# Transformer block: softmax attention, two recurrent mixers and a feed-forward layer

A Trainium2 kernel in Tile, and a series of changes to it. Each change is traced through the code, then its result is given.

The kernel normalises the input, projects it in `z_groups` into DRAM scratch tensors, runs three mixers, and ends with the output projection and a feed-forward layer. The projections, the attention scores and values and the feed-forward layer split each float32 operand into a high and a low part and sum three products in PSUM. `attention` is a generator: for each head `att_prep` loads the operands and computes row maxima into `QB[66:67]`, `att_scores` forms the exponentials, and `att_values`, two steps behind, accumulates the output. `mixers` runs `phase_b` and `phase_c` block by block, and its yields are interleaved with those of other generators. Tile pools give each tag a fixed number of buffers, and Tile derives its waits for the tiles from the order in which the code reads and writes them.

## The inputs

The reference program's inputs, by name, type and shape:

~~~text
x: float32 [1, 2048, 1024]
lb_logits: float32 [1, 256]
norm_mix_g: float32 [1, 1024]
w_in: float32 [1, 1024, 3600]
b_in: float32 [1, 3600]
a_q_g: float32 [1, 64]
a_k_g: float32 [1, 64]
b_conv_w: float32 [1, 4, 512]
out_g: float32 [1, 1024]
w_out: float32 [1, 1024, 1024]
norm_ffn_g: float32 [1, 1024]
w_up: float32 [1, 1024, 5632]
ffn_conv_w: float32 [1, 3, 5632]
ffn_conv_b: float32 [1, 5632]
w_down: float32 [1, 2816, 1024]
~~~

## The kernel

This version passes the check below. Parts that the changes do not touch are left out, as marked.

~~~python
from contextlib import ExitStack
import numpy as np
import concourse.bass as bass
import concourse.tile as tile
from concourse import mybir
from concourse._compat import with_exitstack
F32 = mybir.dt.float32
F32R = mybir.dt.float32r
BF16 = mybir.dt.bfloat16
U8 = mybir.dt.uint8
I32 = mybir.dt.int32
AF = mybir.ActivationFunctionType
ALU = mybir.AluOpType
AX = mybir.AxisListType
PSUM = bass.MemoryType.PSUM
DRAM = bass.MemoryType.DRAM
P = 128
T = 2048
D = 1024
DT = D // P
HD = 64
AH = 8
BH = 4
CH = 4
DFF = 2816
NP = DFF // P
BLK = 512
NBLK = T // BLK
HALF = 1024
EPS = 1e-6
NEG = -1e30
SB, PVB, PFB, SKEW, VB = 2, 1, 4, 2, 2
RZ, RA = 1.8, 2
LEAD0, LEAD = 6, 20
OFF_AQ, OFF_AK, OFF_AV, OFF_AF = 0, 512, 1024, 1536
OFF_BQK, OFF_BV, OFF_BI, OFF_BF, OFF_BO = 1544, 2056, 2312, 2316, 2320
OFF_CQ, OFF_CF, OFF_CI, OFF_CG = 2576, 2832, 3088, 3344
def shape_consts():
    i = np.arange(P)
    ident = np.eye(P, dtype=np.float32)
    mnat = np.where(i[None, :] > i[:, None], np.float32(NEG), np.float32(0)).astype(np.float32)
    mtr = np.where(i[None, :] < i[:, None], np.float32(NEG), np.float32(0)).astype(np.float32)
    s, t = i[:, None], i[None, :]
    masks = []
    h = 1
    while h < P:
        masks.append((s // (2 * h) == t // (2 * h)) & ((s // h) % 2 == 0) & ((t // h) % 2 == 1))
        h *= 2
    cmask = np.stack(masks, 0).astype(np.float32)
# ... lines 50 to 54 left out
    return {
        "ident": ident,
        "mnat": mnat,
        "mtr": mtr,
        "cmask": cmask,
# ... lines 60 to 62 left out
class K:
    def __init__(self, ctx, tc, a, out):
        self.ctx, self.tc, self.nc, self.a, self.out = ctx, tc, tc.nc, a, out
        self.n = 0
    def nm(self, s):
        self.n += 1
        return f"{s}_{self.n}"
    def t(self, pool, shape, dt=F32, tag=None, bufs=None):
        kw = {} if bufs is None else {"bufs": bufs}
        return pool.tile(list(shape), dt, tag=tag, name=self.nm(tag), **kw)
def rms_scale(k, pool, out, ss, n, epsf, tag):
# ... lines 74 to 83 left out
    for _ in range(3):
        nc.vector.tensor_tensor(u, out, out, op=ALU.mult)
        nc.vector.tensor_tensor(u, u, h, op=ALU.mult)
        nc.vector.scalar_tensor_tensor(out, u, 1.5, out, op0=ALU.add, op1=ALU.mult)
def norm_to_T(k, pool, psum, ptag, x, gb, hi, lo, tok, xn=None):
    nc = k.nc
    ss = k.t(pool, [P, 1], tag="nss")
# ... lines 91 to 99 left out
    for q in range(2):
        ps = k.t(psum, [P, 4, P], tag=ptag, bufs=2)
        for j in range(4):
            dt = 4 * q + j
            nc.tensor.transpose(ps[:, j, :], xn[:, dt * P : (dt + 1) * P], k.ident)
        h = hi[:, 4 * q : 4 * q + 4, tok : tok + P]
        nc.scalar.activation(h, ps, AF.Copy)
        nc.vector.tensor_tensor(lo[:, 4 * q : 4 * q + 4, tok : tok + P], ps, h.bitcast(F32), op=ALU.subtract)
def load_split(k, wp, src, tag="w", n=2):
    nc = k.nc
    width = src.shape[1]
    hi = k.t(wp, [P, DT, width], F32R, tag=tag + "hi")
    lo = k.t(wp, [P, DT, width], F32R, tag=tag + "lo")
    for q in range(0, DT, n):
        raw = k.t(wp, [P, n, width], tag=tag + "raw")
        nc.sync.dma_start(raw, src[q * P : (q + n) * P, :].rearrange("(dt p) c -> p dt c", p=P))
        h = hi[:, q : q + n, :]
        nc.scalar.activation(h, raw, AF.Copy)
        nc.gpsimd.tensor_tensor(lo[:, q : q + n, :], raw, h.bitcast(F32), op=ALU.subtract)
    return hi, lo
def mm3(nc, out, lhs, rhs, n, lsl, rsl):
    for i in range(n):
        for j, (a, b) in enumerate(((0, 0), (0, 1), (1, 0))):
            nc.tensor.matmul(out, lsl(lhs[a], i), rsl(rhs[b], i), start=(i == 0 and j == 0), stop=(i == n - 1 and j == 2))
def z_norm(k, hf, pz, wp, psum, spare=()):
    hts = []
    for b in range(2):
        hi = k.t(pz, [P, DT, BLK], F32R, tag="hhi")
        lo = k.t(pz, [P, DT, BLK], F32R, tag="hlo")
        for tt in range(4):
            t0 = hf * HALF + b * BLK + tt * P
            xp, tag, bufs = ((wp, "wraw", 2), *spare)[(4 * b + tt) % (1 + len(spare))]
            x = k.t(xp, [P, D], tag=tag, bufs=bufs)
            k.nc.sync.dma_start(x, k.a["x"][0, t0 : t0 + P, :])
            norm_to_T(k, pz, psum, "t", x, k.gmix, hi, lo, tt * P, xn=x)
        hts.append((hi, lo))
    return hts
def z_groups(k, hf, hts, pz, wp, psum):
    nc = k.nc
    w_in, b_in = k.a["w_in"][0], k.a["b_in"][0]
    def nat_mm(ps, w, b, tt):
        mm3(nc, ps, hts[b], w, DT, lambda x, i: x[:, i, tt * P : (tt + 1) * P], lambda x, i: x[:, i, :])
    def ct_group(off, dst, r0, c):
        w = load_split(k, wp, w_in[:, off : off + 256], n=4)
        for b in range(2):
            for ct in range(2):
                ps = k.t(psum, [P, BLK], tag="w")
                mm3(nc, ps, w, hts[b], DT, lambda x, i: x[:, i, ct * P : (ct + 1) * P], lambda x, i: x[:, i, :])
                st = k.t(pz, [P, BLK], tag="z", bufs=3)
                nc.scalar.activation(st, ps, AF.Identity, bias=k.col[:, c + ct : c + ct + 1])
                t0 = hf * HALF + b * BLK
                nc.sync.dma_start(dst[r0 + ct * P : r0 + (ct + 1) * P, t0 : t0 + BLK], st)
                yield ct == 1
    def nat_group(off, kind, g):
        gated = len(kind) == 2
        width = 264 if gated else 256
        w = load_split(k, wp, w_in[:, off : off + width], n=4)
        bias = k.t(pz, [P, width], tag="bias")
        nc.sync.dma_start(bias, b_in[off : off + width].unsqueeze(0).broadcast_to([P, width]))
        for b in range(2):
            if gated:
                pg = k.t(pz, [P, 4, 36], tag="pg")
                nc.gpsimd.memset(pg, 0.0)
            for tp in range(2):
                t0 = hf * HALF + b * BLK + tp * 2 * P
                z = k.t(pz, [P, 2, 256], tag="z", bufs=3)
                if gated:
                    for i in range(2):
                        ps = k.t(psum, [P, width], tag="w")
                        nat_mm(ps, w, b, 2 * tp + i)
                        nc.vector.tensor_tensor(z[:, i, :], ps[:, 0:256], bias[:, 0:256], op=ALU.add)
                        pgi = pg[:, 2 * tp + i, :]
                        if kind == "va":
                            nc.vector.tensor_tensor(pgi[:, 0:8], ps[:, 256:264], bias[:, 256:264], op=ALU.add)
                        else:
                            nc.vector.tensor_tensor(
                                pgi.rearrange("p (a c) -> p a c", c=4)[:, 0:9:8, :],
                                ps[:, 256:264].rearrange("p (a c) -> p a c", c=4),
                                bias[:, 256:264].rearrange("p (a c) -> p a c", c=4),
                                op=ALU.add,
                            )
                        if i == 0:
                            yield False
                else:
                    ps = k.t(psum, [P, 2, 256], tag="w")
                    for i in range(2):
                        nat_mm(ps[:, i, :], w, b, 2 * tp + i)
                    nc.vector.tensor_tensor(z, ps, bias.unsqueeze(1).broadcast_to([P, 2, 256]), op=ALU.add)
                if kind[0] == "n":
                    nc.sync.dma_start(
                        k.s_n[t0 : t0 + 2 * P, g * 256 : (g + 1) * 256].rearrange("(tt p) c -> p tt c", p=P), z
                    )
                elif kind[0] == "v":
                    z4 = z.rearrange("p tt (h d) -> p tt h d", d=HD)
                    for tt in range(2):
                        v = k.t(pz, [P, 4, 130], F32R, tag="h", bufs=3)
                        nc.gpsimd.memset(v[:, :, 64:65].bitcast(F32), 1.0)
                        nc.gpsimd.memset(v[:, :, 129:130].bitcast(F32), 0.0)
                        nc.scalar.activation(v[:, :, 0:64], z4[:, tt], AF.Copy)
                        nc.gpsimd.tensor_tensor(
                            v[:, :, 65:129], z4[:, tt], v[:, :, 0:64].bitcast(F32), op=ALU.subtract
                        )
                        nc.sync.dma_start(
                            k.s_v[t0 + tt * P : t0 + (tt + 1) * P, 4 * g : 4 * g + 4, :], v.bitcast(F32)
                        )
                else:
                    qk_norm_T(k, pz, psum, z, kind, g, t0)
                if gated and tp == 1:
                    pr = k.t(psum, [36, BLK], tag="t", bufs=2)
                    for tt in range(4):
                        nc.tensor.transpose(pr[:, tt * P : (tt + 1) * P], pg[:, tt, :], k.ident)
                    (gates_a if kind == "va" else gates_b)(k, pz, pr, hf * 2 + b)
                yield tp == 1
    groups = [
        nat_group(OFF_BV, "nb", 0),
        nat_group(OFF_BO, "n", 1),
        nat_group(OFF_CI, "n", 2),
        nat_group(OFF_CG, "n", 3),
        ct_group(OFF_BQK, k.s_bqk, 0, 0),
        ct_group(OFF_BQK + 256, k.s_bqk, 256, 2),
        ct_group(OFF_CQ, k.s_c, 0, 4),
        ct_group(OFF_CQ + 256, k.s_c, 256, 6),
        nat_group(OFF_AK, "k", 0),
        nat_group(OFF_AK + 256, "k", 1),
        nat_group(OFF_AQ, "q", 0),
        nat_group(OFF_AQ + 256, "q", 1),
        nat_group(OFF_AV, "v", 0),
        nat_group(OFF_AV + 256, "va", 1),
    ]
    n = len(groups)
    order = [0, 1, 0, 1] + [i for i in range(2, n - 2) for _ in range(2)] + [n - 2, n - 1, n - 2, n - 1]
    for i in order:
        for end in groups[i]:
            yield
            if end:
                break
def qk_norm_T(k, pz, psum, z, kind, g, t0):
    nc = k.nc
    hi = k.t(pz, [P, 2, 2 * P], F32R, tag="h", bufs=3)
    sq = hi.bitcast(F32).rearrange("p c (a d) -> p (c a) d", d=HD)
    z8 = z.rearrange("p tt (h d) -> p (tt h) d", d=HD)
    nc.scalar.activation(sq, z8, AF.Square)
    ss = k.t(pz, [P, 8], tag="ss")
    nc.vector.tensor_reduce(ss, sq, axis=AX.X, op=ALU.add)
    rstd = k.t(pz, [P, 8], tag="rstd")
    rms_scale(k, pz, rstd, ss, HD, 1.0, "h")
    nc.gpsimd.tensor_tensor(z8, z8, rstd.unsqueeze(2).broadcast_to([P, 8, HD]), op=ALU.mult)
    gcol = k.gq if kind == "q" else k.gk
    dhi, dlo = (k.s_qh, k.s_ql) if kind == "q" else (k.s_kh, k.s_kl)
    ps = k.t(psum, [P, 2, 2 * P], tag="t", bufs=2)
    for c in range(2):
        for tt in range(2):
            nc.tensor.transpose(
                ps[:, c, tt * P : (tt + 1) * P],
                z[:, tt, c * P : (c + 1) * P],
                k.ident,
            )
    lo = k.t(pz, [P, 2, 2 * P], F32R, tag="l", bufs=2)
    nc.scalar.activation(hi, ps, AF.Copy, scale=gcol)
    nc.vector.scalar_tensor_tensor(lo, ps, gcol, hi.bitcast(F32), op0=ALU.mult, op1=ALU.subtract)
    for dst, src in ((dhi, hi), (dlo, lo)):
        nc.sync.dma_start(
            dst[g * 256 : (g + 1) * 256, t0 : t0 + 2 * P].rearrange("(c p) t -> p c t", p=P), src.bitcast(F32)
        )
def log_sigmoid(k, lf, z):
    nc = k.nc
    n = z.shape[0]
    nc.vector.scalar_tensor_tensor(lf, z, -1.0, z, op0=ALU.mult, op1=ALU.max)
    nc.scalar.activation(lf, lf, AF.Tanh, scale=0.5)
    nc.scalar.activation(lf, lf, AF.Ln, scale=0.5, bias=k.half[0:n])
    nc.vector.scalar_tensor_tensor(lf, z, 0.0, lf, op0=ALU.min, op1=ALU.add)
def gates_a(k, pz, pr, blk):
    nc = k.nc
    A = slice(0, AH)
    def g(n, dt=F32):
        return k.t(pz, [P, BLK], dt, tag=f"g{n}", bufs=1)
# ... lines 276 to 285 left out
def gates_b(k, pz, pr, blk):
    nc = k.nc
    G, F = slice(0, 4), slice(32, 36)
    def g(n, dt=F32):
        return k.t(pz, [P, BLK], dt, tag=f"g{n}", bufs=1)
    def ch4(x):
        return x.rearrange("p (c l) -> p c l", l=P)
# ... lines 293 to 325 left out
def phase_b(k, blk, pb, psum):
# ... lines 327 to 371 left out
    for c in range(4):
# ... lines 373 to 413 left out
        for j in range(2):
            pu = k.t(psum, [P, 2, 65], tag="b")
            nc.tensor.matmul(
                pu.rearrange("p a d -> p (a d)"),
                kw[:, 2 * j : 2 * j + 2, :].rearrange("p a d -> p (a d)"),
                v1[:, c, 2 * j : 2 * j + 2, :].rearrange("p a d -> p (a d)"),
                start=True,
                stop=True,
            )
            for i in range(2):
                r = slice(i * HD, (i + 1) * HD)
                nc.vector.scalar_tensor_tensor(
                    k.bstate[r, j, :], k.bstate[r, j, :], dec[r, j, c : c + 1], pu[r, i, :], op0=ALU.mult, op1=ALU.add
                )
    yield
    nd16 = nd.rearrange("p c h d -> p (c h) d")
    den = k.t(pb, [P, 16], tag="b_den")
    nc.vector.scalar_tensor_tensor(den, nd16[:, :, 64], -1.0, nd16[:, :, 64], op0=ALU.mult, op1=ALU.max)
    nc.vector.tensor_tensor(
        den.rearrange("p (c h) -> p c h", h=4), den.rearrange("p (c h) -> p c h", h=4), cols[:, :, 3, :], op=ALU.max
    )
    r = k.t(pb, [P, 16], tag="b_r")
    nc.vector.reciprocal(r, den)
    gate = k.t(pb, [P, 4, 256], tag="p4", bufs=2)
    nc.sync.dma_start(gate, k.s_n[t0 : t0 + BLK, 256:512].rearrange("(tt p) c -> p tt c", p=P))
    nc.scalar.activation(gate, gate, AF.Tanh, scale=0.5)
    nc.vector.scalar_tensor_tensor(
        gate, gate, 1.0, k.gbc[:, 0:256].unsqueeze(1).broadcast_to([P, 4, 256]), op0=ALU.add, op1=ALU.mult
    )
    num = nd16[:, :, 0:64]
    finish_heads(k, pb, num, r, gate, 1.0, t0, 512)
def finish_heads(k, pb, num, r, gate, epsf, t0, col):
    nc = k.nc
    sq = k.t(pb, [P, 16, HD], tag="p4", bufs=2)
    nc.scalar.activation(sq, num, AF.Square)
    ss = k.t(pb, [P, 16], tag="f_ss")
    nc.vector.tensor_reduce(ss, sq, axis=AX.X, op=ALU.add)
    if r is not None:
        nc.vector.tensor_tensor(ss, ss, r, op=ALU.mult)
        nc.vector.tensor_tensor(ss, ss, r, op=ALU.mult)
    s = k.t(pb, [P, 16], tag="f_s")
    rms_scale(k, pb, s, ss, HD, epsf, "f")
    if r is not None:
        nc.vector.tensor_tensor(s, s, r, op=ALU.mult)
    nc.vector.tensor_tensor(sq, num, s.unsqueeze(2).broadcast_to([P, 16, HD]), op=ALU.mult)
    nc.gpsimd.tensor_tensor(sq, sq, gate.rearrange("p c (h d) -> p (c h) d", d=HD), op=ALU.mult)
    nc.sync.dma_start(
        k.s_y[t0 // BLK][:, col : col + 256].rearrange("(tt p) c -> p tt c", p=P),
        sq.rearrange("p (c h) d -> p c (h d)", h=4),
    )
def phase_c(k, blk, pb, psum):
    nc = k.nc
    t0 = blk * BLK
    v = k.t(pb, [P, 4, 256], tag="v", bufs=VB)
    nc.sync.dma_start(v, k.s_n[t0 : t0 + BLK, 512:768].rearrange("(tt p) c -> p tt c", p=P))
    oc = k.t(pb, [P, 4, 2, 2, HD], tag="nd")
    for j in range(2):
        zq = k.t(pb, [P, BLK], tag="ld", bufs=2)
        nc.sync.dma_start(zq, k.s_c[j * P : (j + 1) * P, t0 : t0 + BLK])
        th = k.t(pb, [P, BLK], tag="ld", bufs=2)
        nc.sync.dma_start(th, k.s_c[256 + j * P : 256 + (j + 1) * P, t0 : t0 + BLK])
        nc.scalar.activation(th, th, AF.Tanh, scale=0.5)
        kk = k.t(pb, [P, BLK], tag="c", bufs=4)
# ... lines 477 to 487 left out
        def level(lv):
            for i in range(2):
                r = slice(i * HD, (i + 1) * HD)
                ps = k.t(psum, [P, 4, P], tag="b")
                for c in range(4):
                    cs = slice(c * P, (c + 1) * P)
                    nc.tensor.matmul(ps[:, c, :], kk[r, cs], q[r, cs], start=True, stop=True)
                if lv < 0:
                    nc.vector.tensor_tensor(att[i], ps, k.cdiag.unsqueeze(1).broadcast_to([P, 4, P]), op=ALU.mult)
                else:
                    nc.vector.copy_predicated(att[i], k.cmask[:, lv, :].unsqueeze(1).broadcast_to([P, 4, P]), ps)
        level(-1)
        yield
        nc.vector.tensor_tensor(q, q, tot, op=ALU.mult)
        h, lv = 1, 0
        while h < P:
            level(lv)
            yield
            nb = BLK // (2 * h)
            t2 = tot.rearrange("p (n two) -> p n two", two=2)
# ... lines 508 to 520 left out
        for c in range(4):
# ... lines 522 to 532 left out
            pk = k.t(psum, [P, P], tag="b")
            nc.tensor.transpose(pk, kk[:, cs], k.ident)
            kn = k.t(pb, [P, P], tag="c_kn")
            nc.scalar.activation(kn, pk, AF.Copy)
            pu = k.t(psum, [P, P], tag="b")
            nc.tensor.matmul(pu, kn, v[:, c, j * P : (j + 1) * P], start=True, stop=True)
            for i in range(2):
                r = slice(i * HD, (i + 1) * HD)
                nc.vector.scalar_tensor_tensor(
                    k.cstate[r, j, :],
# ... lines 543 to 549 left out
    for c in range(0, 4, 2):
        gz = k.t(pb, [P, 2, 256], tag="ld", bufs=2)
        gc = gate[:, c : c + 2, :]
        nc.sync.dma_start(gz, k.s_n[t0 + c * P : t0 + (c + 2) * P, 768:1024].rearrange("(tt p) c -> p tt c", p=P))
        nc.scalar.activation(gc, gz, AF.Tanh, scale=0.5)
        nc.vector.scalar_tensor_tensor(gc, gc, 1.0, gz, op0=ALU.add, op1=ALU.mult)
    nc.gpsimd.tensor_tensor(gate, gate, k.gbc[:, 256:512].unsqueeze(1).broadcast_to([P, 4, 256]), op=ALU.mult)
    finish_heads(k, pb, oc.rearrange("p c j i d -> p (c j i) d"), None, gate, 4.0, t0, 768)
def att_prep(k, h, pa, psum, st):
    nc = k.nc
    r = slice(h * HD, (h + 1) * HD)
    QA, KA, QB, KB = (k.t(pa, [P, T], F32R, tag=t) for t in ("QA", "KA", "QB", "KB"))
    V = k.t(pa, [P, 16, 130], F32R, tag="V")
    st.update(QA=QA, KA=KA, QB=QB, KB=KB, V=V, h=h, o=None)
    def ld(dst, src):
        nc.sync.dma_start(dst.bitcast(F32), src)
    ld(QB[0:64], k.s_qh[r])
    ld(KB[0:64], k.s_kh[r])
    ld(QB[64:66], k.s_one[0:2])
    ld(KB[64:66], k.s_fc[h])
    ld(KB[66:67], k.s_one[2:3])
    ld(QA[0:64], k.s_qh[r])
    ld(QA[64:128], k.s_ql[r])
    ld(KA[0:64], k.s_kl[r])
    ld(KA[64:128], k.s_kh[r])
    ld(V, k.s_v[:, h, :].rearrange("(jt p) c -> p jt c", p=P))
    for qb in range(4):
        mx = k.t(pa, [P, 4, 4], tag="mx")
        if qb < 3:
            nc.vector.memset(mx, NEG)
        for i in range(4):
            q0 = qb * BLK + i * P
            for kb in range(qb + 1):
                last = kb == qb
                n = P * (i + 1) if last else BLK
                nn = max(n, 256)
                ps = k.t(psum, [P, BLK], tag="m", bufs=2)
                nc.tensor.matmul(
                    ps[:, 0:nn], QB[0:66, q0 : q0 + P], KB[0:66, kb * BLK : kb * BLK + nn], start=True, stop=not last
                )
                if last:
                    nc.tensor.matmul(ps[:, n - P : n], k.identb, k.mnat, start=False, stop=True)
                nc.vector.tensor_reduce(mx[:, i, kb : kb + 1], ps[:, 0:n], axis=AX.X, op=ALU.max)
                if i < 3 or not last:
                    yield
        m4 = k.t(pa, [P, 4], tag="m4")
        nc.vector.tensor_reduce(m4, mx, axis=AX.X, op=ALU.max)
        pm = k.t(psum, [4, P], tag="m", bufs=2)
        nc.tensor.transpose(pm, m4, k.ident)
        mr = k.t(pa, [4, P], F32R, tag="mr")
        nc.vector.tensor_copy(mr, pm)
        nc.sync.dma_start(
            QB[66:67, qb * BLK : (qb + 1) * BLK].bitcast(F32).rearrange("o (i q) -> o i q", q=P), mr.bitcast(F32)
        )
        yield
def att_scores(k, st, pa, psum, qb, j):
    nc = k.nc
    QA, KA, QB, KB = (st[x] for x in ("QA", "KA", "QB", "KB"))
    js = slice(j * P, (j + 1) * P)
    d = max(j - 4 * qb, 0)
    c0 = min(d * P, 256)
    q0 = d * P
    qs = slice(qb * BLK + c0, (qb + 1) * BLK)
    ps = k.t(psum, [P, BLK], tag="s", bufs=SB)
    nc.tensor.matmul(ps[:, c0:], KB[0:67, js], QB[0:67, qs], start=True, stop=False)
    nc.tensor.matmul(ps[:, c0:], KA[:, js], QA[:, qs], start=False, stop=j < 4 * qb)
    if j >= 4 * qb:
        nc.tensor.matmul(ps[:, q0 : q0 + P], k.identb, k.mtr, start=False, stop=d < 3)
        if d == 3:
            nc.tensor.matmul(ps[:, c0:q0], k.identb, k.allneg, start=False, stop=True)
    pf = k.t(pa, [P, BLK], tag="pf", bufs=PFB)
    nc.scalar.activation(pf[:, c0:], ps[:, c0:], AF.Exp)
    ph = k.t(pa, [P, BLK], F32R, tag="ph", bufs=PFB)
    if j % 2:
        nc.vector.tensor_copy(ph[:, c0:], pf[:, c0:])
    else:
        nc.scalar.activation(ph[:, c0:], pf[:, c0:], AF.Copy)
    pl = k.t(pa, [P, BLK], F32R, tag="pl", bufs=PFB)
    eng = nc.vector if j % 3 == 2 else nc.gpsimd
    eng.tensor_tensor(pl[:, c0:], pf[:, c0:], ph[:, c0:].bitcast(F32), op=ALU.subtract)
    return c0, ph, pl
def att_values(k, st, pa, psum, qb, j, c0, ph, pl):
    nc = k.nc
    V = st["V"]
    if j == 0:
        st["po"] = k.t(psum, [65, BLK], tag="pv", bufs=PVB)
        if qb == 0:
            st["o"] = k.t(pa, [P, 16, 65], tag="ao")
    po, o = st["po"], st["o"]
    nj = 4 * qb + 4
    nc.tensor.matmul(po[:, c0:], V[:, j, 0:65], ph[:, c0:], start=j == 0, stop=False)
    nc.tensor.matmul(po[0:64, c0:], V[:, j, 65:129], ph[:, c0:], start=False, stop=False)
    nc.tensor.matmul(po[:, c0:], V[:, j, 0:65], pl[:, c0:], start=False, stop=j == nj - 1)
    if j < nj - 1:
        return
    oT = k.t(pa, [65, BLK], tag="oT", bufs=1)
    nc.scalar.activation(oT, po, AF.Copy)
    pt = k.t(psum, [P, 4, 65], tag="m", bufs=2)
    for tt in range(4):
        nc.tensor.transpose(pt[:, tt, :], oT[:, tt * P : (tt + 1) * P], k.ident[0:65, 0:65])
    nc.vector.tensor_copy(o[:, 4 * qb : 4 * qb + 4, :], pt)
    if st["h"] == AH - 1:
        att_finish(k, st["h"], pa, o, 4 * qb, 4)
    elif qb == 3:
        att_finish(k, st["h"], pa, o, 0, 16)
def att_finish(k, h, pa, o, t0, n):
    nc = k.nc
    o = o[:, t0 : t0 + n, :]
    r = slice(h * HD, (h + 1) * HD)
    num = o[:, :, 0:64]
    rl = k.t(pa, [P, n], tag="rl")
    nc.vector.reciprocal(rl, o[:, :, 64])
    sq = k.t(pa, [P, n, HD], tag="asq", bufs=1)
    nc.scalar.activation(sq, num, AF.Square)
    ss = k.t(pa, [P, n], tag="ass")
    nc.vector.tensor_reduce(ss, sq, axis=AX.X, op=ALU.add)
    nc.vector.tensor_tensor(ss, ss, rl, op=ALU.mult)
    nc.vector.tensor_tensor(ss, ss, rl, op=ALU.mult)
    s = k.t(pa, [P, n], tag="as")
    rms_scale(k, pa, s, ss, HD, 1.0, "a")
    nc.vector.tensor_tensor(s, s, rl, op=ALU.mult)
    nc.vector.tensor_tensor(sq, num, s.unsqueeze(2).broadcast_to([P, n, HD]), op=ALU.mult)
    nc.gpsimd.tensor_tensor(sq, sq, k.ga[:, r].unsqueeze(1).broadcast_to([P, n, HD]), op=ALU.mult)
    for i in range(0, n, 4):
        nc.sync.dma_start(
            k.s_y[(t0 + i) // 4][:, h * HD : (h + 1) * HD].rearrange("(tt p) d -> p tt d", p=P), sq[:, i : i + 4, :]
        )
def attention(k, pa, psum):
    sts = [{} for _ in range(AH)]
    def preps():
        for h in range(AH):
            yield from att_prep(k, h, pa, psum, sts[h])
    prep = preps()
    for _ in range(LEAD0):
        next(prep)
        yield
    lead, pend = LEAD0, []
    for st in sts:
        for qb in range(4):
            for j in range(4 * qb + 4):
                pend.append((st, pa, psum, qb, j, *att_scores(k, st, pa, psum, qb, j)))
                if len(pend) > SKEW:
                    att_values(k, *pend.pop(0))
                for _ in range(2 if lead < LEAD else 1):
                    next(prep, None)
                    lead += 1
                lead -= 1
                yield
    for x in pend:
        att_values(k, *x)
    yield
def w_out_load(k, pw):
    nc = k.nc
    whi = k.t(pw, [P, DT, D], F32R, tag="wohi")
    wlo = k.t(pw, [P, DT, D], F32R, tag="wolo")
    for ct in range(DT):
        raw = k.t(pw, [P, D], tag="woraw")
        nc.sync.dma_start(raw, k.a["w_out"][0, ct * P : (ct + 1) * P, :])
        nc.scalar.activation(whi[:, ct, :], raw, AF.Copy)
        nc.gpsimd.tensor_tensor(wlo[:, ct, :], raw, whi[:, ct, :].bitcast(F32), op=ALU.subtract)
    return whi, wlo
def phase_out(k, w, po, psum):
    nc, a = k.nc, k.a
    order = list(range(8, 16)) + list(range(8))
    def load(i):
        y = k.t(po, [P, D], tag="yin")
        nc.sync.dma_start(y, k.s_y[i // 4][i % 4 * P : (i % 4 + 1) * P, :])
        nc.sync.dma_start(k.x2[:, i % 8, :], a["x"][0, i * P : (i + 1) * P, :])
        yh = k.t(po, [P, DT, P], F32R, tag="yh")
        yl = k.t(po, [P, DT, P], F32R, tag="yl")
        for q in range(2):
            ps = k.t(psum, [P, 4, P], tag="ty")
            for j in range(4):
                ct = 4 * q + j
                nc.tensor.transpose(ps[:, j, :], y[:, ct * P : (ct + 1) * P], k.ident)
            qs = slice(4 * q, 4 * q + 4)
            nc.scalar.activation(yh[:, qs, :], ps, AF.Copy)
            nc.vector.tensor_tensor(yl[:, qs, :], ps, yh[:, qs, :].bitcast(F32), op=ALU.subtract)
        return yh, yl
    def norm(i):
        j = i % 8
        norm_to_T(k, po, psum, "tn", k.x2[:, j, :], k.gffn, k.h2hi, k.h2lo, j * P)
        if i >= 8:
            ts = slice(j * P, (j + 1) * P)
            nc.sync.dma_start(k.s_x2[ts, :], k.x2[:, j, :])
            nc.sync.dma_start(k.s_hh[:, :, ts], k.h2hi[:, :, ts].bitcast(F32))
            nc.sync.dma_start(k.s_hl[:, :, ts], k.h2lo[:, :, ts].bitcast(F32))
    y = load(order[0])
    for n, i in enumerate(order):
        ynext = load(order[n + 1]) if n + 1 < len(order) else None
        x2 = k.x2[:, i % 8, :]
        for m in range(2):
            ps = k.t(psum, [P, BLK], tag="w", bufs=4)
            ns = slice(m * BLK, (m + 1) * BLK)
            mm3(nc, ps, y, w, DT, lambda v, c: v[:, c, :], lambda v, c: v[:, c, ns])
            nc.vector.tensor_tensor(x2[:, ns], ps, x2[:, ns], op=ALU.add)
        if n > 0:
            norm(order[n - 1])
        y = ynext
    norm(order[-1])
def ffn_half(k, hf, wp, gp, psum):
    nc, a = k.nc, k.a
    w_up, w_down = a["w_up"][0], a["w_down"][0]
    GRP = 2
    def up_tile(ct):
        w = load_split(k, wp, w_up[:, ct * P : (ct + 1) * P], tag="u", n=4)
        ps = k.t(psum, [P, HALF], tag="u")
        for n in range(2):
            ns = slice(n * BLK, (n + 1) * BLK)
            for dt in range(DT):
                for j, (x, y) in enumerate(((w[0], k.h2hi), (w[0], k.h2lo), (w[1], k.h2hi))):
                    nc.tensor.matmul(
                        ps[:, ns], x[:, dt, :], y[:, dt, ns], start=(dt == 0 and j == 0), stop=(dt == DT - 1 and j == 2)
                    )
        def cw(j):
            return k.fcol[:, j, ct : ct + 1]
# ... lines 766 to 776 left out
    def pair(p):
# ... lines 778 to 791 left out
        return gh, gl, dh, dl
    def down(group, last):
        for i in range(8):
            ts = slice(i * P, (i + 1) * P)
# ... lines 796 to 803 left out
            nc.vector.tensor_tensor(k.x2[:, i, :], k.x2[:, i, :], ps, op=ALU.add)
            if last:
                t0 = hf * HALF + i * P
                nc.sync.dma_start(k.out[0, t0 : t0 + P, :], k.x2[:, i, :])
    pend, group = None, []
    for p in range(NP):
        group.append(pair(p))
        if pend is not None:
            down(pend, False)
            pend = None
        if len(group) == GRP:
            pend, group = group, []
    down(pend, True)
def tile_trunk(tc, a, out, stop=None):
    with ExitStack() as ctx:
        _trunk(ctx, tc, a, out, stop)
def merge(main, side, rate):
    due = 0.0
    for _ in main:
        due += rate
        while due >= 1.0:
            due -= 1.0
            if next(side, side) is side:
                break
def _trunk(ctx, tc, a, out, stop):
    nc = tc.nc
    k = K(ctx, tc, a, out)
    def pool(stack, name, bufs, **kw):
        if kw.get("space") is not DRAM:
            kw["reuse_waits"] = "tile"
        return stack.enter_context(tc.tile_pool(name=name, bufs=bufs, **kw))
    dp = pool(ctx, "scratch", 1, space=DRAM)
    for name, shape in (
        ("s_qh", [512, T]),
        ("s_ql", [512, T]),
        ("s_kh", [512, T]),
        ("s_kl", [512, T]),
        ("s_v", [T, AH, 130]),
        ("s_fc", [AH, 2, T]),
        ("s_bqk", [512, T]),
        ("s_c", [512, T]),
        ("s_n", [T, 1024]),
        ("s_rows", [NBLK, P, BLK]),
        ("s_x2", [HALF, 1024]),
        ("s_hh", [P, DT, HALF]),
        ("s_hl", [P, DT, HALF]),
        ("s_one", [3, T]),
    ):
        setattr(k, name, dp.tile(shape, F32, tag=name, name=name))
    k.s_y = [dp.tile([BLK, 1024], F32, tag=f"s_y{b}", name=f"s_y{b}") for b in range(NBLK)]
    cp = pool(ctx, "const", 1)
    k.ident = cp.tile([P, P], F32, tag="ident", name="ident")
    nc.sync.dma_start(k.ident, a["ident"])
    k.halo = cp.tile([P, 2 * NP, 2], F32, tag="halo", name="halo")
    k.fcol = cp.tile([P, 4, 2 * NP], F32, tag="fcol", name="fcol")
    with ExitStack() as mix:
        cm = pool(mix, "cmix", 1)
        def mconst(name, shape, dt=F32, src=None):
            t = cm.tile(list(shape), dt, tag=name, name=name)
            if src is not None:
                nc.gpsimd.dma_start(t, src)
            return t
# ... lines 866 to 868 left out
        with ExitStack() as zs:
# ... lines 870 to 872 left out
            k.gmix = pz.tile([P, D], F32, tag="gmix", name="gmix", bufs=1)
# ... lines 874 to 880 left out
        with ExitStack() as at:
            pa = pool(at, "att", 2)
            psa = pool(at, "psa", SB, space=PSUM)
            k.ga = pa.tile([P, 512], F32, tag="ga", name="ga", bufs=1)
            nc.sync.dma_start(k.ga, a["out_g"][0:1, 0:512].broadcast_to([P, 512]))
            att = attention(k, pa, psa)
            for n, _ in enumerate(mixers(k, (2, 3), pb, psb)):
                for _ in range(RA):
                    next(att, None)
            bc.close()
            wo = ExitStack()
# ... lines 892 to 895 left out
    k.gffn = fx.tile([P, D], F32, tag="gffn", name="gffn")
    nc.sync.dma_start(k.gffn, a["norm_ffn_g"][0:1, :].broadcast_to([P, D]))
    k.x2 = fx.tile([P, 8, D], F32, tag="x2", name="x2")
    k.h2hi = fx.tile([P, DT, HALF], F32R, tag="h2hi", name="h2hi")
    k.h2lo = fx.tile([P, DT, HALF], F32R, tag="h2lo", name="h2lo")
# ... lines 901 to 917 left out
def mixers(k, blks, pb, psum):
    for b in blks:
        yield from phase_b(k, b, pb, psum)
        yield from phase_c(k, b, pb, psum)
def consts(k, a, cp, mconst, pz, psum, cm):
    nc = k.nc
    def cast(dst, src):
        raw = cm.tile([P, P], F32, tag="craw", name=k.nm("craw"))
        nc.gpsimd.dma_start(raw, src)
        nc.vector.tensor_copy(dst, raw)
# ... lines 928 to 961 left out
    def row(r, src):
        nc.gpsimd.dma_start(pk[r : r + src.shape[0] // P, :], src.rearrange("(c p) -> c p", p=P))
# ... lines 964 to 996 left out
_INS = [
# ... lines 998 to 1000 left out
def kernel(**inputs):
# ... lines 1002 to 1007 left out
    for n, v in src.items():
        arrays[f"in_{n}_dram"] = v
        a[n] = nc.dram_tensor(f"in_{n}_dram", v.shape, mybir.dt.from_np(v.dtype), kind="ExternalInput").ap()
    out = nc.dram_tensor("out_0_dram", (1, T, D), F32, kind="ExternalOutput").ap()
# ... lines 1012 to 1016 left out
~~~

## The check

Each version is built for the chip and then run in the instruction-level simulator with its race detector on. The run must end, and the outputs must be finite and agree with the reference within bounds. A version can fail by a data race (a PSUM bank conflict among them), a semaphore race, a deadlock, NaN or inf, wrong values, a read of memory that it has not written, or a refusal by the build. The simulator fills memory that was never written with NaN and refuses most reads of bytes that still belong to an earlier tile. Tile gives a tile its slot at its first write; tiles of one tag take their slots in the order in which the code first writes them, while other ready work may be reordered; a deadlock over slots is found when the kernel is built.

## Change 1, to the kernel above

~~~diff
--- before.py
+++ after.py
@@ -31,7 +31,6 @@
 NEG = -1e30
 SB, PVB, PFB, SKEW, VB = 2, 1, 4, 2, 2
 RZ, RA = 1.8, 2
-LEAD0, LEAD = 6, 20
 OFF_AQ, OFF_AK, OFF_AV, OFF_AF = 0, 512, 1024, 1536
 OFF_BQK, OFF_BV, OFF_BI, OFF_BF, OFF_BO = 1544, 2056, 2312, 2316, 2320
 OFF_CQ, OFF_CF, OFF_CI, OFF_CG = 2576, 2832, 3088, 3344
@@ -139,18 +138,31 @@
     w_in, b_in = k.a["w_in"][0], k.a["b_in"][0]
     def nat_mm(ps, w, b, tt):
         mm3(nc, ps, hts[b], w, DT, lambda x, i: x[:, i, tt * P : (tt + 1) * P], lambda x, i: x[:, i, :])
-    def ct_group(off, dst, r0, c):
+    for g, (off, dst, r0) in enumerate(
+        ((OFF_BQK, k.s_bqk, 0), (OFF_BQK + 256, k.s_bqk, 256), (OFF_CQ, k.s_c, 0), (OFF_CQ + 256, k.s_c, 256))
+    ):
         w = load_split(k, wp, w_in[:, off : off + 256], n=4)
         for b in range(2):
             for ct in range(2):
                 ps = k.t(psum, [P, BLK], tag="w")
                 mm3(nc, ps, w, hts[b], DT, lambda x, i: x[:, i, ct * P : (ct + 1) * P], lambda x, i: x[:, i, :])
                 st = k.t(pz, [P, BLK], tag="z", bufs=3)
-                nc.scalar.activation(st, ps, AF.Identity, bias=k.col[:, c + ct : c + ct + 1])
+                nc.scalar.activation(st, ps, AF.Identity, bias=k.col[:, 2 * g + ct : 2 * g + ct + 1])
                 t0 = hf * HALF + b * BLK
                 nc.sync.dma_start(dst[r0 + ct * P : r0 + (ct + 1) * P, t0 : t0 + BLK], st)
-                yield ct == 1
-    def nat_group(off, kind, g):
+                yield
+    for off, kind, g in (
+        (OFF_BV, "nb", 0),
+        (OFF_BO, "n", 1),
+        (OFF_CI, "n", 2),
+        (OFF_CG, "n", 3),
+        (OFF_AK, "k", 0),
+        (OFF_AK + 256, "k", 1),
+        (OFF_AV, "v", 0),
+        (OFF_AV + 256, "va", 1),
+        (OFF_AQ, "q", 0),
+        (OFF_AQ + 256, "q", 1),
+    ):
         gated = len(kind) == 2
         width = 264 if gated else 256
         w = load_split(k, wp, w_in[:, off : off + width], n=4)
@@ -179,7 +191,7 @@
                                 op=ALU.add,
                             )
                         if i == 0:
-                            yield False
+                            yield
                 else:
                     ps = k.t(psum, [P, 2, 256], tag="w")
                     for i in range(2):
@@ -209,30 +221,7 @@
                     for tt in range(4):
                         nc.tensor.transpose(pr[:, tt * P : (tt + 1) * P], pg[:, tt, :], k.ident)
                     (gates_a if kind == "va" else gates_b)(k, pz, pr, hf * 2 + b)
-                yield tp == 1
-    groups = [
-        nat_group(OFF_BV, "nb", 0),
-        nat_group(OFF_BO, "n", 1),
-        nat_group(OFF_CI, "n", 2),
-        nat_group(OFF_CG, "n", 3),
-        ct_group(OFF_BQK, k.s_bqk, 0, 0),
-        ct_group(OFF_BQK + 256, k.s_bqk, 256, 2),
-        ct_group(OFF_CQ, k.s_c, 0, 4),
-        ct_group(OFF_CQ + 256, k.s_c, 256, 6),
-        nat_group(OFF_AK, "k", 0),
-        nat_group(OFF_AK + 256, "k", 1),
-        nat_group(OFF_AQ, "q", 0),
-        nat_group(OFF_AQ + 256, "q", 1),
-        nat_group(OFF_AV, "v", 0),
-        nat_group(OFF_AV + 256, "va", 1),
-    ]
-    n = len(groups)
-    order = [0, 1, 0, 1] + [i for i in range(2, n - 2) for _ in range(2)] + [n - 2, n - 1, n - 2, n - 1]
-    for i in order:
-        for end in groups[i]:
-            yield
-            if end:
-                break
+                yield
 def qk_norm_T(k, pz, psum, z, kind, g, t0):
     nc = k.nc
     hi = k.t(pz, [P, 2, 2 * P], F32R, tag="h", bufs=3)
@@ -458,7 +447,7 @@
     nc.vector.tensor_tensor(sq, num, s.unsqueeze(2).broadcast_to([P, 16, HD]), op=ALU.mult)
     nc.gpsimd.tensor_tensor(sq, sq, gate.rearrange("p c (h d) -> p (c h) d", d=HD), op=ALU.mult)
     nc.sync.dma_start(
-        k.s_y[t0 // BLK][:, col : col + 256].rearrange("(tt p) c -> p tt c", p=P),
+        k.s_y[t0 : t0 + BLK, col : col + 256].rearrange("(tt p) c -> p tt c", p=P),
         sq.rearrange("p (c h) d -> p c (h d)", h=4),
     )
 def phase_c(k, blk, pb, psum):
@@ -670,31 +659,29 @@
     nc.vector.tensor_tensor(s, s, rl, op=ALU.mult)
     nc.vector.tensor_tensor(sq, num, s.unsqueeze(2).broadcast_to([P, n, HD]), op=ALU.mult)
     nc.gpsimd.tensor_tensor(sq, sq, k.ga[:, r].unsqueeze(1).broadcast_to([P, n, HD]), op=ALU.mult)
-    for i in range(0, n, 4):
-        nc.sync.dma_start(
-            k.s_y[(t0 + i) // 4][:, h * HD : (h + 1) * HD].rearrange("(tt p) d -> p tt d", p=P), sq[:, i : i + 4, :]
-        )
+    nc.sync.dma_start(k.s_y[t0 * P : (t0 + n) * P, h * HD : (h + 1) * HD].rearrange("(tt p) d -> p tt d", p=P), sq)
 def attention(k, pa, psum):
-    sts = [{} for _ in range(AH)]
-    def preps():
-        for h in range(AH):
-            yield from att_prep(k, h, pa, psum, sts[h])
-    prep = preps()
-    for _ in range(LEAD0):
-        next(prep)
+    cur = {}
+    for _ in att_prep(k, 0, pa, psum, cur):
         yield
-    lead, pend = LEAD0, []
-    for st in sts:
+    pend = []
+    for h in range(AH):
+        nxt = {}
+        prep = att_prep(k, h + 1, pa, psum, nxt) if h + 1 < AH else iter(())
+        n = 0
         for qb in range(4):
             for j in range(4 * qb + 4):
-                pend.append((st, pa, psum, qb, j, *att_scores(k, st, pa, psum, qb, j)))
+                pend.append((cur, pa, psum, qb, j, *att_scores(k, cur, pa, psum, qb, j)))
                 if len(pend) > SKEW:
                     att_values(k, *pend.pop(0))
-                for _ in range(2 if lead < LEAD else 1):
+                n += 1
+                if n > 1:
                     next(prep, None)
-                    lead += 1
-                lead -= 1
+                    next(prep, None)
                 yield
+        for _ in prep:
+            yield
+        cur = nxt
     for x in pend:
         att_values(k, *x)
     yield
@@ -713,7 +700,7 @@
     order = list(range(8, 16)) + list(range(8))
     def load(i):
         y = k.t(po, [P, D], tag="yin")
-        nc.sync.dma_start(y, k.s_y[i // 4][i % 4 * P : (i % 4 + 1) * P, :])
+        nc.sync.dma_start(y, k.s_y[i * P : (i + 1) * P, :])
         nc.sync.dma_start(k.x2[:, i % 8, :], a["x"][0, i * P : (i + 1) * P, :])
         yh = k.t(po, [P, DT, P], F32R, tag="yh")
         yl = k.t(po, [P, DT, P], F32R, tag="yl")
@@ -844,13 +831,13 @@
         ("s_c", [512, T]),
         ("s_n", [T, 1024]),
         ("s_rows", [NBLK, P, BLK]),
+        ("s_y", [T, 1024]),
         ("s_x2", [HALF, 1024]),
         ("s_hh", [P, DT, HALF]),
         ("s_hl", [P, DT, HALF]),
         ("s_one", [3, T]),
     ):
         setattr(k, name, dp.tile(shape, F32, tag=name, name=name))
-    k.s_y = [dp.tile([BLK, 1024], F32, tag=f"s_y{b}", name=f"s_y{b}") for b in range(NBLK)]
     cp = pool(ctx, "const", 1)
     k.ident = cp.tile([P, P], F32, tag="ident", name="ident")
     nc.sync.dma_start(k.ident, a["ident"])
~~~

The change turns `z_groups` into two plain loops, makes `s_y` one scratch tensor, and has `attention` run `att_prep` one whole head ahead in place of the `LEAD0`/`LEAD` schedule. Two things are to be checked: whether `att_prep` for head `h + 1` first writes its tiles only after the last `att_values` of head `h - 1`, and whether `phase_out` reads the `s_y` rows that `att_finish` and `finish_heads` write.

`pa` has two buffers per tag by default, so `QA`, `KA`, `QB`, `KB` and `V` of head `h + 1` take the slots of head `h - 1`. With `SKEW` = 2, the entries `j` = 14 and `j` = 15 of head `h - 1` are still in `pend` when head `h` begins. Its first step pops 14 and its second pops 15. Only then is `n` equal to 2, and `if n > 1` starts the new prep, so every reader of the old slots stands earlier in the code. The remaining 39 steps make 78 `next` calls against 40 yields, so the prep of each head after head 0 ends within the head before its own.

`att_finish` counts `t0` in tiles and writes rows from `t0 * P`, columns 0 to 511 over eight heads. `finish_heads` counts `t0` in rows and writes 256 columns at 512 or 768. `phase_out` reads rows from `i * P`, all 1024 columns. The old index, tensor `i // 4` at row `i % 4 * P`, is the same row 128·`i`, so reads still overlap their writers.

The bias column `2 * g` gives 0, 2, 4 and 6, the old `c`.

Verdict: it passes the check.

Result: the version passed the check.

## Change 2, to the kernel above

~~~diff
--- before.py
+++ after.py
@@ -573,35 +573,29 @@
     ld(KA[0:64], k.s_kl[r])
     ld(KA[64:128], k.s_kh[r])
     ld(V, k.s_v[:, h, :].rearrange("(jt p) c -> p jt c", p=P))
-    for qb in range(4):
-        mx = k.t(pa, [P, 4, 4], tag="mx")
-        if qb < 3:
-            nc.vector.memset(mx, NEG)
-        for i in range(4):
-            q0 = qb * BLK + i * P
-            for kb in range(qb + 1):
-                last = kb == qb
-                n = P * (i + 1) if last else BLK
-                nn = max(n, 256)
-                ps = k.t(psum, [P, BLK], tag="m", bufs=2)
-                nc.tensor.matmul(
-                    ps[:, 0:nn], QB[0:66, q0 : q0 + P], KB[0:66, kb * BLK : kb * BLK + nn], start=True, stop=not last
-                )
-                if last:
-                    nc.tensor.matmul(ps[:, n - P : n], k.identb, k.mnat, start=False, stop=True)
-                nc.vector.tensor_reduce(mx[:, i, kb : kb + 1], ps[:, 0:n], axis=AX.X, op=ALU.max)
-                if i < 3 or not last:
-                    yield
-        m4 = k.t(pa, [P, 4], tag="m4")
-        nc.vector.tensor_reduce(m4, mx, axis=AX.X, op=ALU.max)
-        pm = k.t(psum, [4, P], tag="m", bufs=2)
-        nc.tensor.transpose(pm, m4, k.ident)
-        mr = k.t(pa, [4, P], F32R, tag="mr")
-        nc.vector.tensor_copy(mr, pm)
-        nc.sync.dma_start(
-            QB[66:67, qb * BLK : (qb + 1) * BLK].bitcast(F32).rearrange("o (i q) -> o i q", q=P), mr.bitcast(F32)
-        )
-        yield
+    mx = k.t(pa, [P, 16, 4], tag="mx", bufs=1)
+    nc.vector.memset(mx, NEG)
+    for i in range(16):
+        qs = slice(i * P, (i + 1) * P)
+        for kb in range(i // 4 + 1):
+            last = kb == i // 4
+            n = P * (i % 4 + 1) if last else BLK
+            nn = max(n, 256)
+            ps = k.t(psum, [P, BLK], tag="m", bufs=2)
+            nc.tensor.matmul(
+                ps[:, 0:nn], QB[0:66, qs], KB[0:66, kb * BLK : kb * BLK + nn], start=True, stop=not last
+            )
+            if last:
+                nc.tensor.matmul(ps[:, n - P : n], k.identb, k.mnat, start=False, stop=True)
+            nc.vector.tensor_reduce(mx[:, i, kb : kb + 1], ps[:, 0:n], axis=AX.X, op=ALU.max)
+            yield
+    m16 = k.t(pa, [P, 16], tag="m16")
+    nc.vector.tensor_reduce(m16, mx, axis=AX.X, op=ALU.max)
+    pm = k.t(psum, [16, P], tag="m", bufs=2)
+    nc.tensor.transpose(pm, m16, k.ident)
+    mr = k.t(pa, [16, P], F32R, tag="mr", bufs=1)
+    nc.vector.tensor_copy(mr, pm)
+    nc.sync.dma_start(QB[66:67].bitcast(F32).rearrange("o (i q) -> o i q", q=P), mr.bitcast(F32))
 def att_scores(k, st, pa, psum, qb, j):
     nc = k.nc
     QA, KA, QB, KB = (st[x] for x in ("QA", "KA", "QB", "KB"))
~~~

The change makes `att_prep` gather the row maxima of all sixteen query tiles in one `mx` tile and write `QB[66:67]` with one DMA at its end, rather than once per `qb`. Two things are to be checked: whether `attention` issues that DMA before the first `att_scores` of the same head reads `QB[0:67]`, and whether the transposed `m16` rows reach `QB[66:67]` in query order.

`att_prep` now yields once per pair of `i` and `kb`, 4·(1 + 2 + 3 + 4) = 40 times, and the DMA into `QB[66:67]` stands after the fortieth yield, so the 41st resumption issues it. `attention` resumes `prep` only `LEAD0` = 6 times before its first `att_scores`. It then resumes twice per step while `lead < LEAD`: 6 + 28 = 34 after fourteen steps, and one per step from there, so the 41st comes in step 21.

The first `att_scores` of head 0 multiplies `KB[0:67, js]` by `QB[0:67, qs]`. Rows 0 to 65 were loaded, but no instruction traced so far has written row 66 of `QB`. The Trainium skill ("TensorE: Matmul & The Clock Gate") gives a matmul as `lhsT.T @ rhs`, so that row enters every score, and Tile has no earlier write to wait for.

The transpose puts column `i` of `m16` in row `i` of `pm`, and `"o (i q) -> o i q"` sends it to position 128·`i`. The query order is right, but the row arrives 21 steps of scores too late.

Verdict: it reads memory that it has not written, or goes out of bounds.

Result: the version read memory that it had not written, or went out of bounds.

~~~text
RuntimeError: Attempt to read data for sbuf tensor QB_1280_9168 (id: 901) accessed memory that's potentially conflicting with
  - hhi_496_4077 (line 72, 
~~~

## Change 3, on top of change 1

~~~diff
--- before.py
+++ after.py
@@ -562,35 +562,29 @@
     ld(KA[0:64], k.s_kl[r])
     ld(KA[64:128], k.s_kh[r])
     ld(V, k.s_v[:, h, :].rearrange("(jt p) c -> p jt c", p=P))
-    for qb in range(4):
-        mx = k.t(pa, [P, 4, 4], tag="mx")
-        if qb < 3:
-            nc.vector.memset(mx, NEG)
-        for i in range(4):
-            q0 = qb * BLK + i * P
-            for kb in range(qb + 1):
-                last = kb == qb
-                n = P * (i + 1) if last else BLK
-                nn = max(n, 256)
-                ps = k.t(psum, [P, BLK], tag="m", bufs=2)
-                nc.tensor.matmul(
-                    ps[:, 0:nn], QB[0:66, q0 : q0 + P], KB[0:66, kb * BLK : kb * BLK + nn], start=True, stop=not last
-                )
-                if last:
-                    nc.tensor.matmul(ps[:, n - P : n], k.identb, k.mnat, start=False, stop=True)
-                nc.vector.tensor_reduce(mx[:, i, kb : kb + 1], ps[:, 0:n], axis=AX.X, op=ALU.max)
-                if i < 3 or not last:
-                    yield
-        m4 = k.t(pa, [P, 4], tag="m4")
-        nc.vector.tensor_reduce(m4, mx, axis=AX.X, op=ALU.max)
-        pm = k.t(psum, [4, P], tag="m", bufs=2)
-        nc.tensor.transpose(pm, m4, k.ident)
-        mr = k.t(pa, [4, P], F32R, tag="mr")
-        nc.vector.tensor_copy(mr, pm)
-        nc.sync.dma_start(
-            QB[66:67, qb * BLK : (qb + 1) * BLK].bitcast(F32).rearrange("o (i q) -> o i q", q=P), mr.bitcast(F32)
-        )
-        yield
+    mx = k.t(pa, [P, 16, 4], tag="mx", bufs=1)
+    nc.vector.memset(mx, NEG)
+    for i in range(16):
+        qs = slice(i * P, (i + 1) * P)
+        for kb in range(i // 4 + 1):
+            last = kb == i // 4
+            n = P * (i % 4 + 1) if last else BLK
+            nn = max(n, 256)
+            ps = k.t(psum, [P, BLK], tag="m", bufs=2)
+            nc.tensor.matmul(
+                ps[:, 0:nn], QB[0:66, qs], KB[0:66, kb * BLK : kb * BLK + nn], start=True, stop=not last
+            )
+            if last:
+                nc.tensor.matmul(ps[:, n - P : n], k.identb, k.mnat, start=False, stop=True)
+            nc.vector.tensor_reduce(mx[:, i, kb : kb + 1], ps[:, 0:n], axis=AX.X, op=ALU.max)
+            yield
+    m16 = k.t(pa, [P, 16], tag="m16")
+    nc.vector.tensor_reduce(m16, mx, axis=AX.X, op=ALU.max)
+    pm = k.t(psum, [16, P], tag="m", bufs=2)
+    nc.tensor.transpose(pm, m16, k.ident)
+    mr = k.t(pa, [16, P], F32R, tag="mr", bufs=1)
+    nc.vector.tensor_copy(mr, pm)
+    nc.sync.dma_start(QB[66:67].bitcast(F32).rearrange("o (i q) -> o i q", q=P), mr.bitcast(F32))
 def att_scores(k, st, pa, psum, qb, j):
     nc = k.nc
     QA, KA, QB, KB = (st[x] for x in ("QA", "KA", "QB", "KB"))
~~~

The change makes `att_prep` collect the maxima of all sixteen query tiles in a single-buffered `mx` and write the whole of `QB[66:67]` by one DMA after its last yield. Two things are to be checked: whether `attention` runs each head's `att_prep` to its end before that head's first `att_scores`, and whether one buffer each for `mx` and `mr` lets successive heads reuse the slot without deadlock.

The yields in `att_prep` number 4·(1 + 2 + 3 + 4) = 40, and the `m16` reduction, the transpose and the DMA run on the 41st resumption. Head 0 is consumed by `for _ in att_prep(k, 0, pa, psum, cur):`, which ends only when the generator returns. For each later head, 39 of the 40 steps before it pass `if n > 1` and make 78 `next` calls. The 41st falls at `n` = 22, and `for _ in prep:` would drain any remainder. The write of `QB[66:67]` thus precedes `cur = nxt` and every `att_scores` of that head, and Tile makes their matmuls wait for it.

Preps of two heads never overlap, because each is created after the one before it has run to its end. The next `memset` of `mx` therefore follows the last reader of the old `mx`, the `m16` reduction, which needs only earlier code. The next `tensor_copy` into `mr` follows the old DMA, which needs only the old copy and the slot of its own `QB`. Each wait for a slot points to earlier code, so no circle can form.

Verdict: it passes the check.

Result: the version passed the check.

## Change 4, on top of change 3

~~~diff
--- before.py
+++ after.py
@@ -138,9 +138,7 @@
     w_in, b_in = k.a["w_in"][0], k.a["b_in"][0]
     def nat_mm(ps, w, b, tt):
         mm3(nc, ps, hts[b], w, DT, lambda x, i: x[:, i, tt * P : (tt + 1) * P], lambda x, i: x[:, i, :])
-    for g, (off, dst, r0) in enumerate(
-        ((OFF_BQK, k.s_bqk, 0), (OFF_BQK + 256, k.s_bqk, 256), (OFF_CQ, k.s_c, 0), (OFF_CQ + 256, k.s_c, 256))
-    ):
+    def ct_group(off, dst, r0, c):
         w = load_split(k, wp, w_in[:, off : off + 256], n=4)
         for b in range(2):
             for ct in range(2):
~~~

The change replaces the `for` header over the four transposed column groups in `z_groups` with the header of a nested function, `ct_group(off, dst, r0, c)`, and keeps the body. Two things are to be checked: whether `k.s_bqk` and `k.s_c` are still fully written before `phase_b` and `phase_c` read them, and whether `g` in the body's `k.col` slice still selects the bias column of its group.

In the version it starts from, the four passes of the `for` loop hold the only printed stores into `k.s_bqk` and `k.s_c`: two values of `b` times two of `ct` per group, 16 stores per call of `z_groups`. After the diff those lines are the body of `ct_group`. `z_groups` is printed whole, and after the definition it goes straight to `for off, kind, g in (`, whose ten tuples name neither `OFF_BQK` nor `OFF_CQ`. Nothing there calls `ct_group`, and as a local name nothing outside can. The stores fall from 16 to none.

`mixers` runs `phase_b` before `phase_c` in each block, so the unwritten `k.s_bqk`, whose load is among the lines of `phase_b` left out, is met first, and its load brings in the NaN with which the simulator fills such memory. The loads of `zq` and `th` from `k.s_c` would meet the same.

The `g` in the `k.col` slice is now the enclosing variable of the second loop, and the parameter `c` is ignored. That is a second fault, but it is never reached, because the body never runs.

Verdict: it produces NaN or inf.

Result: the version produced NaN or inf.

~~~text
NonfiniteError: s_bqk_63 has 65536 nan elements, 100%
~~~
